# A change to a kernel

A Trainium2 kernel in raw Bass. Each change is traced through the code before it is run; then its result is given, and at the end why.

## The inputs

From the reference program:

~~~python
D_MODEL = 1024
BATCH = 1
SEQ = 256
DEPTH = 1
DEC_BATCH = 1
DEC_SEQ = 64
PAST_LEN = 256
CHUNK = 64
EPS = 1e-6
MLSTM_HEADS = 4
MLSTM_HEAD_DIM = D_MODEL // MLSTM_HEADS
MLSTM_WIDTH = MLSTM_HEADS * MLSTM_HEAD_DIM
CONV_W = 4
GMLP_GROUPS = 4
GMLP_WIDTH = D_MODEL
GMLP_GROUP_DIM = GMLP_WIDTH // GMLP_GROUPS
GMLP_CHUNK = 128
N_MEM = 256
MEM_HEADS = 4
MEM_HEAD_DIM = D_MODEL // MEM_HEADS
MEM_WIDTH = MEM_HEADS * MEM_HEAD_DIM
N_BRANCH = 3
N_GROUPS = 4
EXPERTS_PER_GROUP = 8
N_EXPERTS = N_GROUPS * EXPERTS_PER_GROUP
TOP_K = 2
D_EXPERT = 256
IN_COLS = 4 * MLSTM_WIDTH + 2 * MLSTM_HEADS + 2 * GMLP_WIDTH + MEM_WIDTH + N_BRANCH * D_MODEL
kernel_name = "hybrid_mlstm_gmlp_memattn_hmoe_step"
~~~

The reference program's inputs, by name, type and shape:

~~~text
x_prompt: float32 [1, 256, 1024]
x_sample: float32 [1, 64, 1024]
mem_prompt: float32 [1, 256, 1024]
cache_mem_k: float32 [1, 1, 256, 4, 256]
cache_mem_v: float32 [1, 1, 256, 4, 256]
state_mlstm_C: float32 [1, 1, 4, 256, 256]
state_mlstm_n: float32 [1, 1, 4, 256]
state_mlstm_m: float32 [1, 1, 4]
state_mlstm_conv: float32 [1, 1, 3, 2048]
norm_mix_g: float32 [1, 1024]
w_in: float32 [1, 1024, 10248]
mlstm_i_b: float32 [1, 4]
mlstm_f_b: float32 [1, 4]
mlstm_conv_w: float32 [1, 4, 2048]
mlstm_conv_b: float32 [1, 2048]
mlstm_norm_g: float32 [1, 1024]
gmlp_norm_g: float32 [1, 1024]
gmlp_norm_b: float32 [1, 1024]
gmlp_w_s: float32 [1, 4, 128, 128]
gmlp_b_s: float32 [1, 4, 128]
mem_norm_g: float32 [1, 1024]
w_mem_k: float32 [1, 1024, 1024]
w_mem_v: float32 [1, 1024, 1024]
w_br_mlstm: float32 [1, 1024, 1024]
w_br_gmlp: float32 [1, 1024, 1024]
w_br_mem: float32 [1, 1024, 1024]
w_out: float32 [1, 1024, 1024]
norm_moe_g: float32 [1, 1024]
w_router_group: float32 [1, 1024, 4]
b_router_group: float32 [1, 4]
w_router_expert: float32 [1, 1024, 32]
b_router_expert: float32 [1, 32]
w_exp_gate: float32 [1, 32, 1024, 256]
w_exp_up: float32 [1, 32, 1024, 256]
w_exp_down: float32 [1, 32, 256, 1024]
norm_final_g: float32 [1024]
~~~

## The kernel

This version passes the check below. Parts that the changes do not touch are left out, as marked.

~~~python
import numpy as np
from contextlib import ExitStack
import concourse.bass as bass
from concourse import mybir
FP32 = mybir.dt.float32
FP32R = mybir.dt.float32r
I32 = mybir.dt.int32
U32 = mybir.dt.uint32
ALU = mybir.AluOpType
ACT = mybir.ActivationFunctionType
AX = mybir.AxisListType
D = 1024
KC = D // 128
TP, TS = 256, 64
T = TP + TS
TILES = [(0, 128), (128, 128), (256, 64)]
H, HD = 4, 256
CW = 4
NMEM = 256
G, EPG, DE = 4, 8, 256
E = G * EPG
# ... lines 22 to 24 left out
RING = 2
UW = 2048
# ... lines 27 to 30 left out
SLOTS = 128
LEVELS = -(-T // SLOTS)
NS = 6
STREAM = []
for _x in range(E):
    STREAM += [(_x, "A"), (_x, "B")]
    if _x:
        STREAM += [(_x - 1, "D")]
# ... lines 39 to 45 stand in the diff
P_MIX, P_MEM, P_MOE, P_HN, P_CW, P_CB, P_ALL = 0, 8, 16, 24, 32, 96, 112
def make_steps():
    units, steps = [], []
    def step(kind, *args, ring="ms", eng="D", **kw):
        steps.append(dict(kind=kind, args=args, ring=ring, eng=eng, **kw))
# ... lines 51 to 55 left out
        for half in range(2):
# ... lines 57 to 159 left out
STEPS, UNITS = make_steps()
# ... lines 161 to 163 left out
_by_name = {}
# ... lines 165 to 172 left out
def build_kernel(nc, ins, outs):
    I, O = ins, outs
    ctx = ExitStack()
    with ctx:
        def sb(name, shape, dt=FP32):
            return ctx.enter_context(nc.sbuf_tensor(name, shape, dt))
        def sem(name):
            return ctx.enter_context(nc.semaphore(name))
        place = [0]
# ... lines 182 to 184 left out
        def rounded(name, off, *dims):
            return nc.alloc_sbuf_tensor_at(name, [128, *dims], FP32R, offset=ARENA_AT + 4 * off, align_bytes=32)
        def at(off, *dims):
            n = int(np.prod(dims))
            assert off + n <= ARENA, (off, n)
            v = arena[:, off:off + n]
            if len(dims) == 2:
                v = v.rearrange("p (a b) -> p a b", b=dims[1])
            elif len(dims) == 3:
                v = v.rearrange("p (a b c) -> p a b c", b=dims[1], c=dims[2])
            elif len(dims) == 4:
                v = v.rearrange("p (a b c d) -> p a b c d", b=dims[1], c=dims[2], d=dims[3])
            return v
# ... lines 198 to 203 left out
        XS = region(3 * D)
        xs_tm = at(XS, 3, D)
# ... lines 206 to 212 left out
        RING0 = region(RING * UW)
        ringw = at(RING0, RING, UW)
        SP0 = region(2 * 2 * UW)
# ... lines 216 to 236 left out
        B0 = place[0]
# ... lines 238 to 263 left out
        pair_v = rounded("pair_v", MIX0, KC, 2, TS)
        pair_gv = rounded("pair_gv", Q0 + 3 * D, KC, 2, TS)
        pair_mix = rounded("pair_mix", MIX0, KC, 2, TS)
        gm_g = at(BR0 + 2 * UW, D)
        y_tm = at(B0, 3, D)
        hnT = at(B0 + 2 * KC * T, KC, T)
# ... lines 270 to 278 stand in the diff
        lgT = at(SP0 + 3 * D, T)
# ... lines 280 to 286 stand in the diff
        pone_r = rounded("pone_r", off[0], 2, 3, G * GW)
# ... lines 288 to 291 left out
        key = take(3, G)
# ... lines 293 to 304 left out
        ident = sb("ident", [128, 128])
        iota = sb("iota", [128, E])
        slotno = sb("slotno", [128, SLOTS])
        iog = sb("iog", [128, 3, G])
        before = sb("before", [128, 128])
# ... lines 310 to 337 left out
        rse = sb("rse", [128, H, 3])
        den = sb("den", [128, 2])
        bst = sb("bst", [128, 3, 12])
        bag = sb("bag", [128, 3, 2])
        gidx = sb("gidx", [128, 3, 8], U32)
        eidx = sb("eidx", [128, 3, 8], U32)
# ... lines 344 to 349 stand in the diff
        s_x, s_mem, s_par, s_par2, s_par3, s_ws = sem("x_loaded"), [sem("mem_loaded0"), sem("mem_loaded1")], sem("gate_params_loaded"), sem("rows_loaded"), sem("late_params_loaded"), sem("ws_loaded")
        s_const = sem("constants")
# ... lines 352 to 357 left out
        s_xs = sem("x_scaled")
        ready = {"pj": sem("pj_ready"), "ms": sem("ms_ready"), "hx": sem("hx_ready")}
        freed = {(r, e): sem(f"{r}_evacuated_{e}") for r in ("pj", "ms", "hx") for e in "AD"}
# ... lines 361 to 378 left out
        s_gelu, s_pair, s_top = sem("gv_sample_gelu"), sem("sample_parts_paired"), sem("sample_high_copied")
# ... lines 380 to 386 stand in the diff
        s_xnh, s_xnl, s_mnh, s_mnl = sem("xn_high"), sem("xn_rest"), sem("mn_high"), sem("mn_rest")
        s_avh, s_hTh, s_hTl = sem("attention_high"), sem("heads_high"), sem("heads_rest")
# ... lines 389 to 395 stand in the diff
        m_ht, m_hth, m_htl = sem("moe_hT"), sem("moe_hT_high"), sem("moe_hT_rest")
        m_yh, m_yl = sem("moe_y_high"), sem("moe_y_rest")
        m_scatter, m_add = sem("scattered"), sem("residual_added")
        t_key = sem("level_keys")
        s_frs, s_fin, s_yout = sem("final_scale"), sem("y_final"), sem("y_out")
        block = ctx.enter_context(nc.Block())
        NPJ, NMS = len(_ring_steps["pj"]), len(_ring_steps["ms"])
# ... lines 403 to 405 left out
        def until(engine, semaphore, value):
            if not isinstance(value, int) or value > 0:
                engine.wait_ge(semaphore, value)
# ... lines 409 to 413 left out
        def _(sp):
            for r0, name in ((P_MIX, "norm_mix_g"), (P_MEM, "mem_norm_g")):
                sp.dma_start(prows[r0:r0 + 8, :], I[name][0, :].rearrange("(c p) -> c p", p=128)).then_inc(s_gains, 16)
            for i in range(2):
                sp.dma_start(mem_tm[:, i, :], I["mem_prompt"][0, i * 128:(i + 1) * 128, :]).then_inc(s_mem[i], 16)
            def load_unit(lv, u):
                x, part = STREAM[u]
                if isinstance(lv, int) and u < NS:
                    if u == 0:
                        sp.wait_ge(*done("br", 0, 7))
                    elif u == 1:
                        sp.wait_ge(*done("gate", 1, 7))
                    elif u == 2:
# ... lines 427 to 437 stand in the diff
                        sp.dma_start(dst[:, k * D:(k + 1) * D], I["w_exp_down"][0, x, k * 128:(k + 1) * 128, :]).then_inc(m_full[u % NS], 16)
                else:
                    k0 = 0 if part == "A" else 4
                    for j, name in enumerate(("w_exp_gate", "w_exp_up")):
                        src = I[name][0, x].rearrange("(p k) n -> p k n", k=KC)[:, k0:k0 + 4, :]
                        sp.dma_start(dst[:, j * D:(j + 1) * D].rearrange("p (k n) -> p k n", n=DE), src).then_inc(m_full[u % NS], 16)
            for n, (name, col) in enumerate(UNITS):
                if n == RING:
                    for i, (t0, rows_) in enumerate(TILES):
                        src = I["x_prompt"][0, t0:t0 + rows_, :] if i < 2 else I["x_sample"][0, :, :]
                        sp.dma_start(x_tm[0:rows_, i, :], src).then_inc(s_x, 16)
                if n >= RING:
                    sp.wait_ge(u_lo, n - RING + 1)
                src = I[name][0, :, col:col + 256].rearrange("(k p) n -> p k n", p=128)
                sp.dma_start(ringw[:, n % RING, :].rearrange("p (k n) -> p k n", n=256), src).then_inc(unit_full[n % RING], 16)
# ... lines 453 to 458 left out
            sp.wait_ge(s_more, 1)
            need = sp.value_load(more[0:1, 0:1], min_val=0, max_val=LEVELS - 1)
# ... lines 461 to 465 left out
            for i, (t0, n) in enumerate(TILES):
                sp.wait_ge(s_fin, need * 3 + (i + 1))
                dst = O["y_prompt"][0, t0:t0 + n, :] if i < 2 else O["y_sample"][0]
                sp.dma_start(dst, y_tm[0:n, i, :]).then_inc(s_yout, 16)
            sp.wait_ge(s_yout, 48)
        @block.tensor
        def _(pe):
            mm, tr = nc.tensor.matmul, nc.tensor.transpose
# ... lines 474 to 485 left out
            for s in STEPS:
# ... lines 487 to 551 left out
                elif kind == "xT":
                    i, half = a
# ... lines 554 to 557 left out
                elif kind == "memT":
                    i, half = a
# ... lines 560 to 667 left out
                elif kind == "hT":
                    i, half = a
# ... lines 670 to 680 left out
                elif kind == "hnT":
                    c, = a
                    for j, i in enumerate(RES_ORDER[c // 2]):
                        t0, n = TILES[i]
                        pe.wait_ge(s_xs, 3 + 3 * (c // 2) + j + 1)
# ... lines 686 to 690 left out
                elif kind == "ranks":
                    pe.wait_ge(s_route, 1)
                    ohc = ohg.rearrange("p i g -> p (i g)")
                    mm(b[:, 0:3 * G], before[:, :], ohc, start=True, stop=False)
                    mm(b[:, G:3 * G], ones128[:, :], ohc[:, 0:2 * G], start=False, stop=False)
                    last = mm(b[:, 2 * G:3 * G], ones128[:, :], ohc[:, 0:G], start=False, stop=True)
                elif kind == "totals":
# ... lines 698 to 721 stand in the diff
                for g in range(G):
                    for part in range(2):
                        for i in range(3):
                            cs = slice(g * GW, (g + 1) * GW)
                            last = mm(ms[:, 0, cs], og[:, i, g, :], pone_r[:, part, i, cs],
                                      start=g + part + i == 0, stop=part + i == 3, skip_group_check=True)
                last.then_inc(m_comb, 1)
            def onehots_T(lv, g):
                if g >= 2:
                    pe.wait_ge(m_ohT, G * lv + g - 1)
                for i in range(3):
                    last = tr(ms[:, 2 + g % 2, i * 128:(i + 1) * 128], og_f[:, i, g, :], ident[:, :])
                last.then_inc(m_tr, 1)
            def gate_up(lv, x, part):
                u, g = AT[x, part], x // EPG
                k0 = 0
                if part == "A":
# ... lines 739 to 751 stand in the diff
                pe.wait_ge(m_hid, E * lv + x + 1)
                until(pe, m_htl, E * lv + x - 1)
                if x < 2:
                    pe.wait_ge(m_combined, lv + 1)
                for c in range(2):
                    last = tr(ms[:, x % 2, c * 128:c * 128 + 128], hid[:, x % 2, c * 128:c * 128 + 128], ident[:, :])
                last.then_inc(m_ht, 1)
            def down(lv, x):
                u, e = AT[x, "D"], x % EPG
                pe.wait_ge(m_lo, NU * lv + u + 1)
# ... lines 762 to 764 left out
                for half in range(2):
                    for c in range(2):
                        for m, (xp, wp) in enumerate(PARTS):
                            last = mm(pj[:, 2 + half, :], hidT[:, x % 2, xp, c, :], w_r[u % NS][:, wp, c * D + half * 512:c * D + half * 512 + 512],
                                      start=e == 0 and c + m == 0, stop=e == EPG - 1 and c == 1 and m == 2)
                last.then_inc(m_used, 1)
            def scatter(lv, g, k):
                o = OUTS_OF[g][k]
                i, half = o // 2, o % 2
                gg = G * lv + g
# ... lines 775 to 780 stand in the diff
                    pe.wait_ge(m_yl, 2 * gg + half + 1)
                for part in range(2):
# ... lines 783 to 793 stand in the diff
                    if x:
# ... lines 795 to 800 stand in the diff
                down(lv, E - 1)
                for o in range(6):
                    scatter(lv, G - 1, o)
            pe.wait_ge(*done("res", 3, 2))
# ... lines 805 to 807 left out
            need = pe.value_load(more[0:1, 0:1], min_val=0, max_val=LEVELS - 1)
# ... lines 809 to 813 left out
        def _(act):
# ... lines 815 to 828 left out
            def unit_first_part(n):
                act.wait_ge(unit_full[n % RING], 16 * (n // RING + 1))
                if n >= RING:
                    act.wait_ge(ready["pj"], _last_use[n - RING] + 1)
                af(unit_r[n % RING][:, 0, :], ringw[:, n % RING, :], ACT.Copy).then_inc(u_hi, 1)
            def first_unit_high(half, signal):
                cs = slice(half * (UW // 2), half * (UW // 2) + UW // 2)
                af(unit_r[0][:, 0, cs], ringw[:, 0, cs], ACT.Copy).then_inc(signal, 1)
            def memory_squares(i):
                af(xs_tm[:, i, :], mem_tm[:, i, :], ACT.Square, accum_out=ssx[:, 3 + i:4 + i]).then_inc(s_ss, 1)
# ... lines 839 to 847 stand in the diff
                af(g_, g_, ACT.Gelu_apprx_tanh).then_inc(s_gelu, 1)
# ... lines 849 to 852 left out
            for s in STEPS:
                kind, a = s["kind"], s["args"]
                mine = s["ring"] and s["eng"] == "A"
                if mine:
                    b, free = bank_of(s), freed[s["ring"], "A"]
                    act.wait_ge(ready[s["ring"]], s["at"] + 1)
# ... lines 859 to 864 left out
                elif kind == "xnorm":
                    act.wait_ge(s_x, 48)
                    for i, (t0, n) in enumerate(TILES):
                        af(xs_tm[0:n, i, :], x_tm[0:n, i, :], ACT.Square, accum_out=ssx[0:n, i:i + 1]).then_inc(s_ss, 1)
                    act.wait_ge(s_var, 2)
                    af(sd[:, 0:3], var[:, 0:3], ACT.Sqrt).then_inc(s_sd, 1)
                elif kind == "xT" and a[1] == 1:
# ... lines 872 to 874 left out
                    af(xn_r[:, 0, :, t0:t0 + n], xnT[:, :, t0:t0 + n], ACT.Copy).then_inc(s_xnh, 1)
                elif kind == "memT" and a[1] == 1:
# ... lines 877 to 881 left out
                    af(mn_r[:, 0, :, i * 128:i * 128 + 128], mnT[:, :, i * 128:i * 128 + 128], ACT.Copy).then_inc(s_mnh, 1)
# ... lines 883 to 991 left out
                elif kind == "hT" and a[1] == 1:
# ... lines 993 to 997 left out
                    af(br_r[:, 0, :, t0:t0 + n], oT[:, :, t0:t0 + n], ACT.Copy).then_inc(s_hTh, 1)
                elif kind == "sp":
# ... lines 1000 to 1004 left out
                    af(u_r[:, 0, c, :], uT[:, c, :], ACT.Copy).then_inc(s_uh, 1)
                elif kind == "br" and a[0] == 1:
                    c = a[1]
                    if c == 0:
                        act.wait_ge(*done("br", 0, 7))
                        act.wait_ge(*done("sp", 7))
# ... lines 1011 to 1013 left out
                    af(mix_r[:, 0, c, :], mixT[:, c, :], ACT.Copy).then_inc(s_mixh, 1)
# ... lines 1015 to 1021 left out
                elif kind == "res":
                    u, i = a
                    n = TILES[i][1]
                    k = 3 * u + s["place"]
                    if k in (1, 4):
                        unit_high(0, k // 4)
                    if k == 0:
                        act.wait_ge(s_gvout, 16)
# ... lines 1030 to 1040 stand in the diff
                elif kind == "hnT" and a[0] % 2 == 0:
                    c, = a
                    af(hnT[:, c, :], b[:, 0:T], ACT.Copy).then_inc(free, 1)
                elif kind == "moe_norm":
                    act.wait_ge(s_var, 5)
# ... lines 1046 to 1054 stand in the diff
                    act.wait_ge(s_lgx, 1)
# ... lines 1056 to 1065 stand in the diff
                if x == 0:
                    act.wait_ge(m_combined, lv + 1)
                af(sgh[:, x % 2, :], pj[:, x % 2, 0:DE], ACT.Silu, scale=comb[:, x // EPG, EPG:EPG + 1]).then_inc(m_silu, 1)
            def hidden_high(lv, x):
                act.wait_ge(m_ht, E * lv + x + 1)
                if x >= 2:
                    act.wait_ge(m_used, NU * lv + AT[x - 2, "D"] + 1)
                af(hidT[:, x % 2, 0, :, :].rearrange("p a b -> p (a b)"), ms[:, x % 2, 0:DE], ACT.Copy).then_inc(m_hth, 1)
            def onehots_T(lv, g):
                act.wait_ge(m_tr, G * lv + g + 1)
                af(ohT[:, g, :], ms[:, 2 + g % 2, 0:384], ACT.Copy).then_inc(m_ohT, 1)
            def y_high(lv, g):
                act.wait_ge(m_used, NU * lv + AT[EPG * g + EPG - 1, "D"] + 1)
                until(act, m_scatter, 6 * (G * lv + g))
# ... lines 1080 to 1089 stand in the diff
                    if g and e == 1:
                        y_high(lv, g - 1)
                    if x + 1 < E:
# ... lines 1093 to 1098 stand in the diff
                    if x < E:
                        unit_high(lv, AT[x, "D"])
                y_high(lv, G - 1)
                if isinstance(lv, int):
                    act.wait_ge(s_sd, 5)
                af(sd[:, 23:24], var[:, 23:24], ACT.Sqrt)
                for k, o in enumerate(OUTS_OF[G - 1]):
                    i, half = o // 2, o % 2
                    n, cs = TILES[i][1], slice(half * 512, half * 512 + 512)
                    act.wait_ge(m_add, 6 * G * lv + (6 * (G - 1) + k + 1))
                    af(y_tm[0:n, i, cs], x_tm[0:n, i, cs], ACT.Square, scale=D ** -0.5, accum_out=ssx[0:n, 2 * i + half:2 * i + half + 1]).then_inc(s_ss, 1)
# ... lines 1110 to 1112 left out
            need = act.value_load(more[0:1, 0:1], min_val=0, max_val=LEVELS - 1)
            with act.If(need >= 1):
                with act.Fori(1, LEVELS) as lv:
# ... lines 1116 to 1123 stand in the diff
        @block.vector
        def _(dve):
# ... lines 1126 to 1157 left out
            v.memset(ssx[:, :], 1.0).then_inc(s_init, 1)
# ... lines 1159 to 1172 stand in the diff
            def rest(dst, x, high, count, value, signal):
                dve.wait_ge(count, value)
                v.tensor_tensor(dst, x, high, ALU.subtract).then_inc(signal, 1)
            def unit_rest(lv, u):
                dve.wait_ge(m_hi, NU * lv + u + 1)
                v.tensor_tensor(w_r[u % NS][:, 1, :], raw_w[u % NS], w_r[u % NS][:, 0, :], ALU.subtract).then_inc(m_lo, 1)
# ... lines 1179 to 1190 left out
            for s in STEPS:
                kind, a = s["kind"], s["args"]
                mine = s["ring"] and s["eng"] == "D"
                if (mine and kind != "router") or kind == "sc":
                    b, free = bank_of(s), freed[s["ring"], "D"]
                    dve.wait_ge(ready[s["ring"]], s["at"] + 1)
# ... lines 1197 to 1209 left out
                elif kind in ("xT", "memT"):
                    i, half = a
                    n = TILES[i][1]
                    dst, t0, p0 = {"xT": (xnT, TILES[i][0], P_MIX), "memT": (mnT, i * 128, P_MEM)}[kind]
# ... lines 1214 to 1345 left out
                elif kind == "hT":
                    i, half = a
# ... lines 1348 to 1356 left out
                elif kind in ("v", "gv") and a[1] == 2:
                    u = a[0]
                    x_ = v_tm[0:TS, 2, u, 0:HD] if kind == "v" else gv_tm[0:TS, 2, u * 256:u * 256 + 256]
# ... lines 1360 to 1381 left out
                elif kind == "sp":
# ... lines 1383 to 1393 left out
                    dve.wait_ge(*done("sp", c))
# ... lines 1395 to 1412 left out
                elif kind == "res":
                    u, i = a
                    n = TILES[i][1]
                    x_ = x_tm[0:n, i, u * 256:u * 256 + 256]
                    if i == 2:
                        link(v.tensor_tensor(x_, x_, b[TS:2 * TS, 0:256], ALU.add))
                    v.tensor_tensor(x_, x_, b[0:n, 0:256], ALU.add).then_inc(free, 1)
                    if (u, i) == (0, 0):
                        dve.wait_ge(s_gm, 16)
                    dve.wait_ge(*done("res", u, i))
                    cs = slice(u * 256, u * 256 + 256)
                    v.tensor_tensor(xs_tm[0:n, i, cs], x_tm[0:n, i, cs], gm_g[0:n, cs], ALU.mult).then_inc(s_xs, 1)
                    if (u, i) == (0, 1):
# ... lines 1426 to 1433 stand in the diff
                elif kind == "moe_norm":
# ... lines 1435 to 1438 left out
                    dve.wait_ge(s_par3, 16 * 4)
# ... lines 1440 to 1445 stand in the diff
                    ins.then_inc(free, 1)
# ... lines 1447 to 1455 left out
                    dve.wait_ge(s_const, 2)
                    v.tensor_tensor(ohg, iog[:, :, :], gid.to_broadcast([128, 3, G]), ALU.is_equal).then_inc(s_route, 1)
# ... lines 1458 to 1466 left out
                    v.tensor_tensor(expo[:, :, G:G + 1], emax[:, :, 1:2], emax[:, :, 0:1], ALU.subtract).then_inc(s_lgx, 1)
                elif kind == "ranks":
                    ins = v.scalar_tensor_tensor(key, b[:, 0:3 * G].rearrange("p (i g) -> p i g", g=G), 1.0, ohg, ALU.add, ALU.mult)
# ... lines 1470 to 1478 stand in the diff
                    link(v.tensor_scalar(cnt[:, 1:2], cnt[:, 0:1], SLOTS + 0.5, None, ALU.is_ge))
                    for lv in range(2, LEVELS):
                        link(v.tensor_scalar(cnt[:, 2:3], cnt[:, 0:1], lv * SLOTS + 0.5, None, ALU.is_ge))
                        link(v.tensor_tensor(cnt[:, 1:2], cnt[:, 1:2], cnt[:, 2:3], ALU.add))
                    v.tensor_copy(more[:, :], cnt[:, 1:2]).then_inc(s_more, 1)
# ... lines 1484 to 1507 left out
                    v.tensor_tensor(pone_r[:, 1, :, :], weights, pone_r[:, 0, :, :], ALU.subtract).then_inc(s_pone, 1)
                if s["ring"] == "pj" and s["last"] and s["unit"] + RING < len(UNITS):
                    unit_second_part(s["unit"] + RING)
            def hidden(lv, x):
                dve.wait_ge(m_silu, E * lv + x + 1)
                until(dve, m_ht, E * lv + x - 1)
                v.scalar_tensor_tensor(hid[:, x % 2, :], pj[:, x % 2, DE:2 * DE], comb[:, x // EPG, x % EPG:x % EPG + 1], sgh[:, x % 2, :], ALU.mult, ALU.mult).then_inc(m_hid, 1)
            def hidden_rest(lv, x):
                dve.wait_ge(m_hth, E * lv + x + 1)
                v.tensor_tensor(hidT[:, x % 2, 1, :, :].rearrange("p a b -> p (a b)"), ms[:, x % 2, 0:DE], hidT[:, x % 2, 0, :, :].rearrange("p a b -> p (a b)"),
                                ALU.subtract).then_inc(m_htl, 1)
            def y_rest(lv, g):
                for half in range(2):
                    dve.wait_ge(m_yh, 2 * (G * lv + g) + half + 1)
                    cols_ = slice(half * 512, half * 512 + 512)
                    v.tensor_tensor(yo[:, 1, cols_], pj[:, 2 + half, :], yo[:, 0, cols_], ALU.subtract).then_inc(m_yl, 1)
            def add_result(lv, g, k):
                o = OUTS_OF[g][k]
                i, half = o // 2, o % 2
                n = TILES[i][1]
                dve.wait_ge(m_scatter, 6 * (G * lv + g) + k + 1)
# ... lines 1529 to 1534 stand in the diff
                v.tensor_copy(comb[:, :, :].rearrange("p g e -> p (g e)"), ms[:, 0, 0:G * GW]).then_inc(m_combined, 1)
                dve.wait_ge(m_combined, lv + 1)
                for x in range(1, E + 1):
                    g, e = x // EPG, x % EPG
                    hidden(lv, x - 1)
                    if g and e == 1:
# ... lines 1541 to 1546 stand in the diff
                    if x < E:
                        unit_rest(lv, AT[x, "D"])
# ... lines 1549 to 1562 left out
                for i, (t0, n) in enumerate(TILES):
                    v.scalar_tensor_tensor(y_tm[0:n, i, :], x_tm[0:n, i, :], rs[0:n, i:i + 1], nf_g[0:n, :], ALU.mult, ALU.mult).then_inc(s_fin, 1)
            level(0)
            dve.wait_ge(s_more, 1)
            need = dve.value_load(more[0:1, 0:1], min_val=0, max_val=LEVELS - 1)
            with dve.If(need >= 1):
                with dve.Fori(1, LEVELS) as lv:
# ... lines 1570 to 1581 stand in the diff
        @block.gpsimd
        def _(pool):
# ... lines 1584 to 1590 left out
            link(g.memset(ident[:, :], 0.0))
            g.affine_select(out=ident[:, :], in_=ident[:, :], compare_op=ALU.not_equal, fill=1.0, base=0, pattern=[[-1, 128]], channel_multiplier=1).then_inc(s_const, 1)
            g.memset(ones128[:, :], 1.0)
            g.memset(wrow[:, KC * (G + E):], 0.0).then_inc(s_wrz, 1)
            g.iota(iota[:, :], pattern=[[1, E]], base=0, channel_multiplier=0, allow_small_or_imprecise_dtypes=True)
# ... lines 1596 to 1601 stand in the diff
            g.affine_select(out=sel[0:H, :, :], in_=sel[0:H, :, :], compare_op=ALU.not_equal, fill=1.0, base=0, pattern=[[-1, H], [0, 128]], channel_multiplier=1).then_inc(s_const, 1)
            pool.wait_ge(s_const, 2)
            def pair_samples(dst, x_r):
                for part in range(2):
                    g.tensor_copy(dst[:, :, part, :], x_r[:, part, :, TP:T]).then_inc(s_pair, 1)
# ... lines 1607 to 1629 left out
            for s in STEPS:
                kind, a = s["kind"], s["args"]
                if kind == "bc":
                    h, = a
                    pool.wait_ge(s_wexp, h + 1)
                    for c0, n in ((0, 128), (256, 128), (384, 64)):
                        g.affine_select(out=wt[0:n, h, c0:c0 + n], in_=wt[0:n, h, c0:c0 + n], compare_op=ALU.is_ge, fill=0.0, base=0,
                                        pattern=[[1, n]], channel_multiplier=-1).then_inc(s_wt, 1)
                elif kind == "wsT":
                    pool.wait_ge(*done("wsT"))
                    g.affine_select(out=wsT[:, :, :], in_=wsT[:, :, :], compare_op=ALU.is_ge, fill=0.0, base=0,
                                    pattern=[[0, H], [1, 128]], channel_multiplier=-1).then_inc(s_wsT, 1)
# ... lines 1642 to 1678 left out
                elif kind == "c1" and a[2] == 1:
# ... lines 1680 to 1682 left out
                    pool.dma_start(C[0, 0, h].rearrange("(k p) e -> p k e", p=128), src[:, :, 0:HD]).then_inc(out, 16)
# ... lines 1684 to 1697 stand in the diff
            pool.wait_ge(s_cvout, 32)
# ... lines 1699 to 1723 left out
~~~

## The check

Each version is built for the chip and then run in the instruction-level simulator with its race detector on. The run must end, and the outputs must be finite and agree with the reference within bounds. A version can fail by a data race, a semaphore race, a deadlock, NaN or inf, wrong values, a read of memory that it has not written, or a refusal by the build. The simulator fills memory that was never written with NaN and refuses most reads of bytes that still belong to an earlier tile.

## Change 1, to the kernel above

~~~diff
--- before.py
+++ after.py
@@ -39,7 +39,7 @@
 STREAM += [(E - 1, "D")]
 NU = len(STREAM)
 AT = {what: u for u, what in enumerate(STREAM)}
-NQ = 2 * KC
+ROWS_AT = {5: 1, 9: 2, 17: 3}
 OUTS_OF = [(0, 1, 2, 3, 4, 5)] * (G - 1) + [(0, 2, 4, 1, 3, 5)]
 QK0, V0, O0, I0, F0, U0, GV0, MQ0, GATE0 = 0, 2048, 3072, 4096, 4100, 4104, 5128, 6152, 7176
 RES_ORDER = ((0, 1, 2), (0, 1, 2), (0, 1, 2), (2, 0, 1))
@@ -270,9 +270,6 @@
         SLOT_AT = (BR0, XN0, Q0, Q0 + 2 * UW, SP0 + 2 * UW, RING0)
         w_r = [rounded(f"w_r{k}", o, 2, UW) for k, o in enumerate(SLOT_AT)]
         raw_w = [at(o + UW, UW) for o in SLOT_AT]
-        hn_h = rounded("hn_h", SP0, 3, KC, 128)
-        hn_l = rounded("hn_l", RING0, 3, KC, 128)
-        hn_r = (hn_h, hn_l)
         yo = rounded("yo", SP0, 2, D)
         ohT = rounded("ohT", SP0 + 2 * D, G, 3 * 128)
         hid = at(SP0 + 2 * D + G * 384, 2, DE)
@@ -280,7 +277,8 @@
         hidT = rounded("hidT", XN0 + 2 * UW, 2, 2, 2, 128)
         sgh = at(Q0 + 4 * UW, 2, DE)
         assert Q0 + 4 * UW + 2 * DE <= B0
-        xg = rounded("xg", B0, KC, 2, G * SLOTS)
+        xrow = at(B0, G, D)
+        xg = [rounded(f"xg{k}", B0 + G * D + k * 2 * KC * SLOTS, KC, 2, SLOTS) for k in range(2)]
         og = rounded("og", B0 + 2 * KC * G * SLOTS, 3, G, SLOTS)
         og_f = at(B0 + 2 * KC * G * SLOTS, 3, G, SLOTS)
         off[0] = B0 + 2 * KC * G * SLOTS + 3 * G * SLOTS
@@ -344,6 +342,11 @@
         cnt = sb("cnt", [1, 8])
         comb = sb("comb", [128, G, GW])
         more = sb("more", [1, 1], I32)
+        tokf = sb("tokf", [128, 3, 2])
+        waited = sb("waited", [1, 1])
+        tokid = sb("tokid", [128, 3, 2], FP32R)
+        slot_token = sb("slot_token", [128, G], U32)
+        x_rows = nc.dram_tensor("x_rows", (T, D), FP32, kind="Internal").ap()
         pj = ctx.enter_context(nc.psum_tensor("pj", [128, 4, 512], FP32))
         ms = ctx.enter_context(nc.psum_tensor("ms", [128, 4, 512], FP32))
         BANKS = {"pj": pj, "ms": ms, "hx": ms}
@@ -380,7 +383,7 @@
         s_gng, s_gnd, s_gvout = sem("gn_loaded"), sem("gv_normed"), sem("gv_out")
         s_nfg, s_gm = sem("nf_g_loaded"), sem("moe_g_loaded")
         s_lgx, s_lge, s_route, s_pone = sem("router_arg"), sem("router_exp"), sem("routed"), sem("expert_weights_split")
-        s_hnh, s_hnl, s_hnz = sem("hn_high"), sem("hn_rest"), sem("hn_cleared")
+        s_tokid, s_rows = sem("token_numbers"), sem("x_rows_written")
         s_wrz, s_logits, s_lgT, s_more = sem("router_weights_cleared"), sem("logits_summed"), sem("logits_copied"), sem("levels_counted")
         u_hi, u_lo = sem("dense_unit_high"), sem("dense_unit_rest")
         u0_hi, u0_lo = sem("first_unit_half_high"), sem("first_unit_half_rest")
@@ -389,7 +392,8 @@
         s_uh, s_ul, s_mixh, s_mixl = sem("u_high"), sem("u_rest"), sem("mixture_high"), sem("mixture_rest")
         m_full = [sem(f"expert_unit_full{i}") for i in range(NS)]
         m_hi, m_lo, m_used = sem("unit_high"), sem("unit_rest"), sem("unit_used")
-        m_onehot, m_gather, m_xg = sem("token_onehots"), sem("gathered"), sem("x_copied")
+        m_onehot, m_slot, m_index = sem("token_onehots"), sem("slot_tokens_summed"), sem("slot_tokens_copied")
+        m_row, m_rowT, m_xgh, m_xgl = [sem(f"slot_rows_loaded{k}") for k in range(G)], sem("slot_rows_T"), sem("slot_x_high"), sem("slot_x_rest")
         m_comb, m_combined = sem("slot_weights_summed"), sem("slot_weights_copied")
         m_tr, m_ohT = sem("onehots_transposed"), sem("onehots_T_copied")
         m_silu, m_hid = sem("moe_silu"), sem("moe_hidden")
@@ -427,11 +431,15 @@
                         sp.wait_ge(*done("br", 1, 7))
                         sp.wait_ge(s_gvout, 16)
                     elif u == 4:
+                        for j, i in enumerate(RES_ORDER[3]):
+                            t0, n = TILES[i]
+                            sp.wait_ge(s_xs, 3 + 9 + j + 1)
+                            sp.dma_start(x_rows[t0:t0 + n, :], xs_tm[0:n, i, :]).then_inc(s_rows, 16)
                         sp.wait_ge(ready["pj"], NPJ)
+                    elif u == 5:
+                        sp.wait_ge(u_lo, len(UNITS))
                 else:
                     sp.wait_ge(m_used, NU * lv + u - NS + 1)
-                if u == NS - 1:
-                    sp.wait_ge(m_gather, NQ * (lv + 1))
                 dst = raw_w[u % NS]
                 if part == "D":
                     for k in range(2):
@@ -698,24 +706,29 @@
                     for i in range(3):
                         last = mm(b[:, 0:G], ones128[:, :], ohg[:, i, :], start=i == 0, stop=i == 2)
                 last.then_inc(ready[s["ring"]], 1)
-            gather_banks = (ms[:, 2, :], ms[:, 3, :], pj[:, 2, :], pj[:, 3, :])
-            def gather(lv):
+            def slot_tokens(lv):
                 until(pe, m_add, 6 * G * lv)
-                until(pe, m_yl, 2 * G * lv)
-                pe.wait_ge(s_hnh, 3 * lv + 6)
                 if isinstance(lv, int):
-                    pe.wait_ge(s_hnz, 2)
-                for q in range(NQ):
-                    c, part = q % KC, q // KC
-                    if q == KC:
-                        pe.wait_ge(s_hnl, 3 * lv + 6)
-                    if q >= 4:
-                        pe.wait_ge(m_xg, NQ * lv + q - 3)
+                    pe.wait_ge(s_tokid, 1)
+                for g in range(G):
+                    pe.wait_ge(m_onehot, G * lv + g + 1)
                     for i in range(3):
-                        if q == 0:
-                            pe.wait_ge(m_onehot, 3 * lv + i + 1)
-                        last = mm(gather_banks[q % 4], hn_r[part][:, i, c, :], og[:, i, :, :].rearrange("p g s -> p (g s)"), start=i == 0, stop=i == 2)
-                    last.then_inc(m_gather, 1)
+                        last = mm(ms[:, 3, 2 * g:2 * g + 2], og[:, i, g, :], tokid[:, i, :], start=i == 0, stop=i == 2)
+                    last.then_inc(m_slot, 1)
+            def slot_rows_T(lv, g):
+                if g == 0:
+                    until(pe, m_yl, 2 * G * lv)
+                elif g == 1:
+                    pe.wait_ge(m_ohT, G * lv + G)
+                elif g == 3:
+                    pe.wait_ge(m_add, 6 * G * lv + 6)
+                pe.wait_ge(m_row[g], 16 * lv + 16)
+                banks = pj if g == 0 else ms
+                cols_of = xrow[:, g, :].rearrange("s (p k) -> s k p", k=KC)
+                for half in range(2):
+                    for k in range(4):
+                        last = tr(banks[:, 2 + half, k * 128:(k + 1) * 128], cols_of[:, 4 * half + k, :], ident[:, :])
+                    last.then_inc(m_rowT, 1)
             def slot_weights(lv):
                 pe.wait_ge(s_pone, 1)
                 until(pe, m_htl, E * lv)
@@ -739,13 +752,13 @@
                     until(pe, m_hid, E * lv + x - 1)
                 else:
                     k0 = 4
-                if x == 0:
-                    pe.wait_ge(m_xg, NQ * lv + (NQ - 4 if part == "A" else NQ))
+                if x % EPG == 0:
+                    pe.wait_ge(m_xgl, 2 * (G * lv + g) + (1 if part == "A" else 2))
                 pe.wait_ge(m_lo, NU * lv + u + 1)
                 w = w_r[u % NS].rearrange("p a (h k n) -> p a k h n", h=2, n=DE)
                 for k in range(4):
                     for m, (xp, wp) in enumerate(PARTS):
-                        last = mm(pj[:, x % 2, :].rearrange("p (h n) -> p h n", h=2), xg[:, k0 + k, xp, g * SLOTS:(g + 1) * SLOTS], w[:, wp, k, :, :],
+                        last = mm(pj[:, x % 2, :].rearrange("p (h n) -> p h n", h=2), xg[g % 2][:, k0 + k, xp, :], w[:, wp, k, :, :],
                                   start=k0 + k + m == 0, stop=k0 + k == KC - 1 and m == 2)
                 last.then_inc(m_used, 1)
             def hidden_T(lv, x):
@@ -775,6 +788,8 @@
                 if k == 0:
                     pe.wait_ge(m_ohT, G * (lv + 1))
                     until(pe, m_add, 6 * gg)
+                    if g < 2:
+                        pe.wait_ge(m_xgl, 2 * (G * lv + g + 2) + 2)
                 elif k >= 2:
                     pe.wait_ge(m_add, 6 * gg + k - 1)
                 if k == 0 or half != OUTS_OF[g][k - 1] % 2:
@@ -783,11 +798,13 @@
                     last = mm(ms[:, 2 + k % 2, :], ohT[:, g, i * 128:(i + 1) * 128], yo[:, part, half * 512:half * 512 + 512], start=part == 0, stop=part == 1)
                 last.then_inc(m_scatter, 1)
             def level(lv):
-                gather(lv)
-                slot_weights(lv)
+                slot_tokens(lv)
+                slot_rows_T(lv, 0)
                 for x in range(E):
                     g, e = x // EPG, x % EPG
                     gate_up(lv, x, "A")
+                    if x == 0:
+                        slot_weights(lv)
                     if x:
                         hidden_T(lv, x - 1)
                     gate_up(lv, x, "B")
@@ -795,6 +812,8 @@
                         down(lv, x - 1)
                     if 1 <= x <= G:
                         onehots_T(lv, x - 1)
+                    if x in ROWS_AT:
+                        slot_rows_T(lv, ROWS_AT[x])
                     if g and e >= 2:
                         scatter(lv, g - 1, e - 2)
                 hidden_T(lv, E - 1)
@@ -839,9 +858,6 @@
             def unit_high(lv, u):
                 act.wait_ge(*loaded(lv, u))
                 af(w_r[u % NS][:, 0, :], raw_w[u % NS], ACT.Copy).then_inc(m_hi, 1)
-            def hn_high(i, p0, p1):
-                n = TILES[i][1]
-                af(hn_h[0:n, i, :, p0:p1], xs_tm[0:n, i, KC * p0:KC * p1].rearrange("t (p k) -> t k p", k=KC), ACT.Copy).then_inc(s_hnh, 1)
             def sample_gelu(u):
                 act.wait_ge(*done("gv", u, 2))
                 g_ = gv_tm[0:TS, 2, u * 256:u * 256 + 256]
@@ -1030,11 +1046,6 @@
                     if k == 9:
                         act.wait_ge(*done("hT", 2, 1))
                         af(sd[:, 23:24], var[:, 23:24], ACT.Sqrt)
-                    if u == 3:
-                        if k == 9:
-                            act.wait_ge(ready["pj"], _by_name["res", 2, 2]["at"] + 1)
-                            act.wait_ge(s_xs, 3 + 9)
-                        hn_high(i, 0, 96)
                     act.wait_ge(*done("res", u, i))
                     act.wait_ge(s_ss, 5 + k)
                     af(junk[0:n, :], x_tm[0:n, i, u * 256:(u + 1) * 256], ACT.Square, accum_out=sq[0:n, i, u:u + 1]).then_inc(s_ss, 1)
@@ -1046,9 +1057,6 @@
                     af(sd[:, 20:23], var[:, 20:23], ACT.Sqrt).then_inc(s_sd, 1)
                     act.wait_ge(s_logits, 1)
                     af(lgT, ms[:, 3, 0:T], ACT.Copy).then_inc(s_lgT, 1)
-                    act.wait_ge(s_xs, 3 + 12)
-                    for i in range(3):
-                        hn_high(i, 96, 128)
                     unit_high(0, 2)
                     unit_high(0, 3)
                 elif kind == "lgt":
@@ -1056,10 +1064,13 @@
                     af(expo.rearrange("p a b -> p (a b)"), expo.rearrange("p a b -> p (a b)"), ACT.Exp).then_inc(s_lge, 1)
                 if s["ring"] == "pj" and s["last"] and s["unit"] + RING < len(UNITS):
                     unit_first_part(s["unit"] + RING)
-            gather_banks = (ms[:, 2, :], ms[:, 3, :], pj[:, 2, :], pj[:, 3, :])
-            def x_copy(lv, q):
-                act.wait_ge(m_gather, NQ * lv + q + 1)
-                af(xg[:, q % KC, q // KC, :], gather_banks[q % 4], ACT.Copy).then_inc(m_xg, 1)
+            def slot_x_high(lv, g):
+                if g >= 2:
+                    act.wait_ge(m_used, NU * lv + AT[EPG * (g - 1) - 1, "B"] + 1)
+                banks = pj if g == 0 else ms
+                for half in range(2):
+                    act.wait_ge(m_rowT, 2 * (G * lv + g) + half + 1)
+                    af(xg[g % 2][:, 4 * half:4 * half + 4, 0, :], banks[:, 2 + half, :].rearrange("p (k s) -> p k s", s=SLOTS), ACT.Copy).then_inc(m_xgh, 1)
             def silu_gate(lv, x):
                 act.wait_ge(m_used, NU * lv + AT[x, "B"] + 1)
                 until(act, m_hid, E * lv + x - 1)
@@ -1080,10 +1091,8 @@
                 for half in range(2):
                     af(yo[:, 0, half * 512:half * 512 + 512], pj[:, 2 + half, :], ACT.Copy).then_inc(m_yh, 1)
             def level(lv):
-                for q in range(NQ):
-                    x_copy(lv, q)
-                for u in range(4, 5):
-                    unit_high(lv, u)
+                slot_x_high(lv, 0)
+                unit_high(lv, 4)
                 for x in range(1, E + 1):
                     g, e = x // EPG, x % EPG
                     silu_gate(lv, x - 1)
@@ -1093,6 +1102,8 @@
                         unit_high(lv, AT[x + 1, "A"])
                     if 2 <= x <= G + 1:
                         onehots_T(lv, x - 2)
+                    if x - 1 in ROWS_AT:
+                        slot_x_high(lv, ROWS_AT[x - 1])
                     hidden_high(lv, x - 1)
                     if x + 1 < E:
                         unit_high(lv, AT[x + 1, "B"])
@@ -1116,8 +1127,6 @@
                     with act.If(need >= lv):
                         act.wait_ge(m_scatter, 6 * G * lv)
                         act.wait_ge(s_fin, 3 * lv)
-                        for i in range(3):
-                            hn_high(i, 0, 128)
                         for u in range(4):
                             unit_high(lv, u)
                         level(lv)
@@ -1159,14 +1168,19 @@
             v.memset(onesr[:, :], 1.0)
             dve.wait_ge(s_init, 1)
             def token_onehots():
-                for i in range(3):
-                    v.tensor_tensor(og[:, i, :, :], slotno[:, :].unsqueeze(1).to_broadcast([128, G, SLOTS]),
-                                    key[:, i, :].unsqueeze(2).to_broadcast([128, G, SLOTS]), ALU.is_equal).then_inc(m_onehot, 1)
-            def hn_rest(i, p0, p1, value):
-                n = TILES[i][1]
-                dve.wait_ge(s_hnh, value)
-                v.tensor_tensor(hn_l[0:n, i, :, p0:p1], xs_tm[0:n, i, KC * p0:KC * p1].rearrange("t (p k) -> t k p", k=KC), hn_h[0:n, i, :, p0:p1],
-                                ALU.subtract).then_inc(s_hnl, 1)
+                for g in range(G):
+                    v.tensor_tensor(og[:, :, g, :], slotno[:, :].unsqueeze(1).to_broadcast([128, 3, SLOTS]),
+                                    key[:, :, g:g + 1].to_broadcast([128, 3, SLOTS]), ALU.is_equal).then_inc(m_onehot, 1)
+            def slot_indices(lv):
+                for g in range(G):
+                    dve.wait_ge(m_slot, G * lv + g + 1)
+                    v.tensor_copy(slot_token[:, g:g + 1], ms[:, 3, 2 * g:2 * g + 1]).then_inc(m_index, 1)
+            def slot_x_rest(lv, g):
+                banks = pj if g == 0 else ms
+                for half in range(2):
+                    dve.wait_ge(m_xgh, 2 * (G * lv + g) + half + 1)
+                    x_ = xg[g % 2][:, 4 * half:4 * half + 4, :, :]
+                    v.tensor_tensor(x_[:, :, 1, :], banks[:, 2 + half, :].rearrange("p (k s) -> p k s", s=SLOTS), x_[:, :, 0, :], ALU.subtract).then_inc(m_xgl, 1)
             def unit_second_part(n):
                 dve.wait_ge(u_hi, n + 1)
                 v.tensor_tensor(unit_r[n % RING][:, 1, :], ringw[:, n % RING, :], unit_r[n % RING][:, 0, :], ALU.subtract).then_inc(u_lo, 1)
@@ -1426,8 +1440,6 @@
                         unit_rest(0, 0)
                     elif (u, i) == (1, 1):
                         unit_rest(0, 1)
-                    if u == 3 and s["place"] < 2:
-                        hn_rest(i, 0, 96, s["place"] + 1)
                 elif kind == "hnT" and a[0] % 2:
                     c, = a
                     v.tensor_copy(hnT[:, c, :], b[:, 0:T]).then_inc(free, 1)
@@ -1440,6 +1452,8 @@
                 elif kind == "logits" and a[0] == KC - 1:
                     v.memset(lg[64:128, 2, :], 0.0)
                     link(v.memset(group8, -3.0e38))
+                    dve.wait_ge(s_const, 2)
+                    v.tensor_copy(tokid[:, :, :], tokf[:, :, :]).then_inc(s_tokid, 1)
                 elif kind == "lgt":
                     for i, (t0, n) in enumerate(TILES):
                         ins = v.scalar_tensor_tensor(lg[0:n, i, :], b[0:n, i * 128:i * 128 + G + E], rs[0:n, 20 + i:21 + i], wrb[0:n, :], ALU.mult, ALU.add)
@@ -1470,9 +1484,7 @@
                     ins.then_inc(free, 1)
                     dve.wait_ge(*done("ranks"))
                     token_onehots()
-                    hn_rest(RES_ORDER[3][2], 0, 96, 3)
-                    for i in range(3):
-                        hn_rest(i, 96, 128, 4 + i)
+                    slot_indices(0)
                 elif kind == "totals":
                     link(v.tensor_reduce(cnt[:, 0:1], b[0:1, 0:G], axis=AX.X, op=ALU.max))
                     v.tensor_copy(cnt[:, 3:4], cnt[:, 0:1]).then_inc(free, 1)
@@ -1529,6 +1541,7 @@
                 x_ = x_tm[0:n, i, half * 512:half * 512 + 512]
                 v.tensor_tensor(x_, x_, ms[0:n, 2 + k % 2, :], ALU.add).then_inc(m_add, 1)
             def level(lv):
+                slot_x_rest(lv, 0)
                 for u in range(2, 5):
                     unit_rest(lv, u)
                 dve.wait_ge(m_comb, lv + 1)
@@ -1541,6 +1554,8 @@
                         y_rest(lv, g - 1)
                     if x + 1 < E:
                         unit_rest(lv, AT[x + 1, "A"])
+                    if x - 1 in ROWS_AT:
+                        slot_x_rest(lv, ROWS_AT[x - 1])
                     hidden_rest(lv, x - 1)
                     if x + 1 < E:
                         unit_rest(lv, AT[x + 1, "B"])
@@ -1570,12 +1585,9 @@
                     with dve.If(need >= lv):
                         dve.wait_ge(m_scatter, 6 * G * lv)
                         v.tensor_scalar(key, key, -float(SLOTS), None, ALU.add).then_inc(t_key, 1)
-                        for part in hn_r:
-                            v.memset(part[64:128, 2, :, :].bitcast(FP32), 0.0)
                         dve.wait_ge(t_key, lv)
                         token_onehots()
-                        for i in range(3):
-                            hn_rest(i, 0, 128, 3 * lv + (4 + i))
+                        slot_indices(lv)
                         for u in range(2):
                             unit_rest(lv, u)
                         level(lv)
@@ -1596,6 +1608,7 @@
             g.iota(slotno[:, :], pattern=[[1, SLOTS]], base=1, channel_multiplier=0, allow_small_or_imprecise_dtypes=True)
             link(g.iota(iog[:, :, :], pattern=[[0, 3], [1, G]], base=0, channel_multiplier=0, allow_small_or_imprecise_dtypes=True))
             link(g.memset(iog[64:128, 2, :], -5.0))
+            g.iota(tokf[:, :, :], pattern=[[128, 3], [0, 2]], base=0, channel_multiplier=1, allow_small_or_imprecise_dtypes=True)
             link(g.memset(before[:, :], 1.0))
             g.affine_select(out=before[:, :], in_=before[:, :], compare_op=ALU.is_gt, fill=0.0, base=0, pattern=[[1, 128]], channel_multiplier=-1)
             link(g.memset(sel[0:H, :, :], 0.0))
@@ -1684,14 +1697,27 @@
                     pool.dma_start(n[0, 0, h].rearrange("(k p a) -> p k a", p=128, a=1), src[:, :, HD:HD + 1], allow_slow_non_contiguous=True).then_inc(out, 16)
                     if seq == 1 and h < 2:
                         load_state(h + 2)
-                elif kind == "res" and a == (3, 2):
-                    pool.wait_ge(ready["pj"], _by_name["res", 2, 2]["at"] + 1)
-                    g.memset(hn_h[64:128, 2, :, :].bitcast(FP32), 0.0).then_inc(s_hnz, 1)
-                    pool.wait_ge(u_lo, len(UNITS))
-                    g.memset(hn_l[64:128, 2, :, :].bitcast(FP32), 0.0).then_inc(s_hnz, 1)
                 elif kind == "u" and a[0] == 7:
                     pool.wait_ge(s_gnd, 3)
                     pool.dma_start(O["gmlp_v_sample"][0, 0], gv_tm[0:64, 2, :]).then_inc(s_gvout, 16)
+            def gather_rows(lv):
+                for k in range(G):
+                    if isinstance(lv, int):
+                        pool.wait_ge(m_index, G * lv + k + 1)
+                    pool.indirect_dma_start(xrow[:, k, :], None, x_rows, bass.IndirectOffsetOnAxis(slot_token[:, k:k + 1], 0)).then_inc(m_row[k], 16)
+            pool.wait_ge(s_rows, 48)
+            pool.wait_ge(ready["pj"], NPJ)
+            gather_rows(0)
+            pool.wait_ge(s_more, 1)
+            need = pool.value_load(more[0:1, 0:1], min_val=0, max_val=LEVELS - 1)
+            with pool.If(need >= 1):
+                with pool.Fori(1, LEVELS) as lv:
+                    with pool.If(need >= lv):
+                        pool.wait_ge(s_fin, 3 * lv)
+                        g.memset(waited[:, :], 0.0)
+                        pool.wait_ge(m_index, G * lv + G)
+                        g.memset(waited[:, :], 0.0)
+                        gather_rows(lv)
             pool.wait_ge(s_nfg, 16)
             pool.wait_ge(s_mout, 32)
             pool.wait_ge(s_memout, 64)
~~~

### Trace

1. Hunks in order.
- Constants: `NQ` goes, `ROWS_AT = {5: 1, 9: 2, 17: 3}` comes.
- Arena: `hn_h`, `hn_l` go; `xrow` at B0, two `xg` buffers after it.
- Storage: `tokf`, `waited`, `tokid`, `slot_token`, and DRAM `x_rows`.
- Semaphores: `s_tokid`, `s_rows`, `m_slot`, `m_index`, `m_row[4]`, `m_rowT`, `m_xgh`, `m_xgl`.
- SP: three stores to `x_rows`; the unit 5 wait becomes `u_lo`.
- PE: `slot_tokens` in ms bank 3, `slot_rows_T` in pj or ms banks 2 and 3; `slot_weights` moves.
- ACT: `slot_x_high`. DVE: onehots per group, `slot_indices`, `slot_x_rest`, `tokid`.
- Pool: `tokf` iota, indirect gathers, the level loop.

2. Arena sums. `xrow` takes G*D = 4096 words from B0. Each `xg` takes 8*2*128 = 2048 words, at B0+4096 and B0+6144, ending at B0+8192. `og` starts at B0 + 2*8*512 = B0+8192, so they meet exactly. `y_tm` covers B0 to B0+3072, so it lies over `xrow`; `hnT` covers B0+5120 to B0+7680, over both `xg`. The direct additions are under 100 bytes a partition, and the total cannot be formed from the printed lines.

3. Who protects `hnT` from the `xg` write? ACT waits for `m_rowT`, signalled by PE after all its STEPS, including the logits matmuls that read `hnT`. That order is PE's own program order with in-order matmul completion.

4. Who protects B0 from the gather? Pool waits for `s_rows >= 48`, for `ready["pj"] >= NPJ`, and for `m_index`, which DVE raises after `ranks`. On later levels `pool.wait_ge(s_fin, 3 * lv)` follows the final writes and reads of `y_tm`. The buffers on lines 238 to 263 are left out.

5. `x_rows`: for j = 0, 1, 2 SP waits for `s_xs` 13, 14, 15, the last column part of each tile. Earlier parts come earlier on DVE. Three increments of 16 make 48 and Pool waits for all, so the partial-count hazard for DMA semaphores does not arise. Channel order: the row is viewed as `(p k)`, and the weights are loaded as `(p k) n`; they agree.

6. Token numbers. `tokf[p, i, :]` is 128*i+p. Empty slots sum to 0, a legal row, and their weight is 0. Rows 64 to 127 of tile 2 have `iog` -5, so no onehot is set. DVE writes `tokid` after `s_const >= 2`; the `tokf` iota precedes that increment on Pool. PE waits for `s_tokid`. The copy to U32 is a legal VectorE read of PSUM.

7. `slot_tokens` against `slot_indices`. PE, for g:
`pe.wait_ge(m_onehot, G * lv + g + 1)`, then three matmuls into `ms[:, 3, 2 * g:2 * g + 2]`, then `last.then_inc(m_slot, 1)`.
DVE issues all four onehots, then for each g:
`dve.wait_ge(m_slot, G * lv + g + 1)` and a copy from `ms[:, 3, 2 * g:2 * g + 1]`.
All four groups share one bank, ms 3. Is anything keeping PE out of it while DVE reads?

8. Level 0 by hand. If PE keeps up, g = 0 ends after onehot 1, g = 1 after onehot 2, g = 2 after onehot 3. Onehot 4 finishes and raises `m_onehot` to 4. PE then writes columns 6 and 7 of bank 3 in three matmuls. DVE's next instruction waits for `m_slot >= 1`, already met, and reads column 0 of bank 3. Both start from the same event. If PE is late, `m_slot` = 1 releases DVE while PE goes straight to g = 1, since `m_onehot` is already 4. Neither case has a PE wait on `m_index`.

9. Do the disjoint columns excuse it? The Trainium skill's page on PSUM says a collision is per bank and 32-partition quadrant, whatever the address, and that TensorE writes with VectorE reads at disjoint columns raise it. Both accesses cover all 128 partitions, so every quadrant is shared. The data of column 0 survives `start=True` of g = 1, which clears bits only; the values are not the issue. The other shared-bank users here, such as `slot_weights` with a single `m_comb`, signal after their last write.

10. `slot_rows_T(lv, 0)`: half 0 in pj bank 2, half 1 in bank 3, each signalled separately, so ACT reads bank 2 while PE writes bank 3. ACT high then DVE rest on one bank: DVE waits for `m_xgh`, ACT moves to the other bank. This alternation is clean.

11. Rows 1 at PE x = 5: the wait for `m_ohT` 4 means ACT has left ms 2 and 3; ACT does group 3 in its trip 5, so it can be met. Rows 2 at x = 9 has no bank wait of its own, but `gate_up(8, "B")` has waited for `m_xgl` 4, after DVE's reads of group 1. Scatter (0, 0) at x = 10 waits for `m_xgl` 6, supplied in DVE trip 10. Rows 3 at x = 17 waits for `m_add` 6; the scatters it needs run at x = 10 to 15. The add calls lie on left-out lines.

12. `xg` reuse: group 2 writes `xg[0]` after unit (7, "B") is used, group 3 writes `xg[1]` after (15, "B"). Across levels `m_rowT` comes from PE after its earlier gate_up matmuls. Closed by PE order.

13. Does DVE waiting inside `ranks` block PE? The `free` increment precedes `token_onehots()`, and PE reaches `slot_tokens` through `totals` alone. The old gather wrote ms 2 and 3 before DVE's totals read was ordered, so totals is not in bank 3. No cycle shows.

14. Removed waits. Unit 5 overwrites RING0 after `u_lo` covers all dense units. ACT's dropped waits guarded `hn_h` at SP0; the next printed ACT write there, `lgT`, follows `s_logits`. Slot 4 still waits for NPJ.

15. Later levels repeat step 8, with `m_onehot` at 4*lv+g+1. The `waited` memsets are both Pool writes and are there to place waits.

16. Weighing: the bookkeeping of rows, slots and the schedule holds where printed. The unordered pair is PE's bank 3 write of group g+1 against DVE's bank 3 read of group g, met at the first routing, on every schedule. It touches disjoint bytes, so it is seen only by a check made per bank. The forecast is a PSUM bank conflict, with a pass the main alternative.

Verdict before the run: it fails with a data race (chance of passing: 42 in 100).

### Result

The version failed with a data race.

~~~text
PsumBankConflict: PSUM bank conflict (core 0): DVE READ(ms) and the earlier PE WRITE(ms) both use PSUM bank 7, partitions 0-31, and nothing orders them: the earlier instruction is PE instruction #3637 and engine DVE is only synchronized with PE instructions through #3634.
Prior Instruction I-5315 :  PE Matmult out=[dt.float32@ms_set+1538:[[2048, 128], [1, 2]]] in=[dt.float32r@tokid_set+4:[[6, 128], [1, 2]], dt.float32r@og_71_set+1152:[[1536, 128], [1, 128]]] start_tensor_calc=False stop_tensor_calc=True tile_size=(128, 128) tile_position=(0, 0)  update:S[slot_tokens_summed]++1
Current Instruction I-12151 : DVE TensorCopy wait:S[slot_tokens_summed]>=1 out=[dt.uint32@slot_token_set:[[4, 128], [1, 1]]] in=[dt.float32@ms_set+1536:[[2048, 128], [1, 1]]]  update:S[slot_tokens_copied]++1
~~~

## Trying a fix

Steps 7 and 8 found this. The message's DVE TensorCopy reads column 1536 (ms bank 3, its bank 7) after `slot_tokens_summed` >= 1, synchronized through PE #3634. PE #3637, the next group's last matmul at +1538, is unordered. One wait for all G sums closes every such pair.

~~~diff
--- before.py
+++ after.py
@@ -1174,5 +1174,5 @@
             def slot_indices(lv):
                 for g in range(G):
-                    dve.wait_ge(m_slot, G * lv + g + 1)
+                    dve.wait_ge(m_slot, G * lv + G)
                     v.tensor_copy(slot_token[:, g:g + 1], ms[:, 3, 2 * g:2 * g + 1]).then_inc(m_index, 1)
             def slot_x_rest(lv, g):
~~~

With the count `G * lv + G`, DVE reads bank 3 only after the level's last token sum. PE's next writes there follow `m_xgl`, raised after all four copies. PE's sums wait for no `m_index`, and DVE issues all four onehots before the first copy, so no cycle is added and no space is used. What remains is a second fault hidden behind the first, in the indirect gathers, the later levels or the left-out lines. Chance of passing: 73 in 100.

The patched version passed the check.

The run confirms that waiting for `G * lv + G` closes the pair on every level simulated; the patched version was not run on a chip. It cures the fault: no DVE copy now reads the bank before its last sum. It gives up the overlap of the first three copies with the later sums, and at level 0 that of their gathers too; on later levels Pool already waited for all four copies. A PE wait on `m_index` before each next group would also order them.

## Why change 1 failed

By the Trainium skill's page on PSUM, two engines on one bank and quadrant collide whatever columns they use, so a count that covers one group does not release a bank still being written.

Before the change, each `m_gather` count followed the last matmul of its own bank. PE took the next of four banks, and came back to one only after `pe.wait_ge(m_xg, NQ * lv + q - 3)`, the wait for its evacuation. The change dropped both protections.

By the same page a trn2 chip would be harmed when the accesses overlap: it raises `PSUM_COLLISION` and mostly returns wrong data to the reader, here row indices.

The trace in hindsight. The cause is the real one, and steps 7 to 9 decided it. The forecast named the right fault.

Step 14 is false in "the next printed ACT write there, `lgT`": `hn_h` held 3*8*128 = 3072 words from SP0, and `lgT` starts at SP0 + 3*D = SP0+3072, just past it. Printed ACT writes that do fall in that range are `ohT` and `yo`.

Step 4 is inexact in "and reads of `y_tm`": the printed reads are SP's output stores, which wait for `s_fin` at `need * 3 + (i + 1)` and so come after the last level; the wait at `3 * lv` follows the earlier levels' writes only.

Step 13 placed totals by inference, since `bank_of` is left out. Steps 4 and 11 also leaned on left-out lines.

The patched version leaves the stores, `xg` reuse and the `slot_rows_T` schedule as they were, and the simulator accepted it, so no second fault showed behind the first.

To carry over. When a change sums several groups into disjoint columns of one PSUM bank, in the same 32-partition quadrants, and signals another engine after each group, check that the writer waits for each read before its next write to that bank, or that the reader waits for the bank's last write.
